# A change to a kernel

A Trainium2 kernel in Tile for eight cores. Each change is traced through the code before it is run; then its result is given, and at the end why.

## The inputs

From the reference program:

~~~python
D_MODEL = 1024
BATCH = 1
SEQ = 512
DEPTH = 2
HEAD_DIM = 64
N_SB_HEADS = 12
SB_WIDTH = N_SB_HEADS * HEAD_DIM
N_MEM_HEADS = 4
MEM_WIDTH = N_MEM_HEADS * HEAD_DIM
MEM_TOKENS = 256
MIX_WIDTH = SB_WIDTH + MEM_WIDTH
POOL_WINDOWS = (2, 4, 8, 16)
N_POOL_GROUPS = len(POOL_WINDOWS)
POOL_WIDTH = SB_WIDTH
POOL_GROUP = POOL_WIDTH // N_POOL_GROUPS
D_FF = -(-8 * D_MODEL // (3 * 256)) * 256
SB_BLOCK = 128
N_A_LAYERS = DEPTH // 2
N_B_LAYERS = DEPTH - N_A_LAYERS
EPS = 1e-6
kernel_name = "yoco_pool_stickbreak_hybrid"
_drawn_inputs = setup_float32
def setup_float32(seed: int = 0) -> dict:
    key = jax.random.key(0)
    ks = jax.random.split(key, 24)
    f32 = jnp.float32
    out_gain = (2.0 * DEPTH) ** -0.5
    def w(k, shape, fan_in, gain=1.0):
        return jax.random.normal(k, shape, f32) * (gain * fan_in ** -0.5)
    def g(k, shape):
        return 1.0 + 0.05 * jax.random.normal(k, shape, f32)
    na, nb = N_A_LAYERS, N_B_LAYERS
    return {
        "x": jax.random.normal(ks[0], (BATCH, SEQ, D_MODEL), f32),
        "mem": jax.random.normal(ks[1], (BATCH, MEM_TOKENS, D_MODEL), f32),
        "mem_norm": g(ks[2], (D_MODEL,)),
        "a_norm_mix": g(ks[3], (na, D_MODEL)),
        "a_w_in": w(ks[4], (na, D_MODEL, MIX_WIDTH), D_MODEL),
        "a_w_group": w(ks[5], (na, N_POOL_GROUPS, POOL_GROUP, POOL_GROUP), POOL_GROUP),
        "a_scale": g(ks[6], (na, POOL_WIDTH)),
        "a_w_mem_kv": w(ks[7], (na, D_MODEL, 2 * MEM_WIDTH), D_MODEL),
        "a_w_out": w(ks[8], (na, MIX_WIDTH, D_MODEL), MIX_WIDTH, out_gain),
        "a_norm_ffn": g(ks[9], (na, D_MODEL)),
        "a_w_gu": w(ks[10], (na, D_MODEL, 2 * D_FF), D_MODEL),
        "a_w_down": w(ks[11], (na, D_FF, D_MODEL), D_FF, out_gain),
        "kv_norm": g(ks[12], (D_MODEL,)),
        "w_kv": w(ks[13], (D_MODEL, 2 * SB_WIDTH), D_MODEL),
        "b_norm_mix": g(ks[14], (nb, D_MODEL)),
        "b_w_q": w(ks[15], (nb, D_MODEL, MIX_WIDTH), D_MODEL),
        "b_w_mem_kv": w(ks[16], (nb, D_MODEL, 2 * MEM_WIDTH), D_MODEL),
        "b_w_out": w(ks[17], (nb, MIX_WIDTH, D_MODEL), MIX_WIDTH, out_gain),
        "b_norm_ffn": g(ks[18], (nb, D_MODEL)),
        "b_w_gu": w(ks[19], (nb, D_MODEL, 2 * D_FF), D_MODEL),
        "b_w_down": w(ks[20], (nb, D_FF, D_MODEL), D_FF, out_gain),
        "final_norm": g(ks[21], (D_MODEL,)),
    }
def setup_float32(seed=0):
    import zlib
    import numpy as np
    out = dict(_drawn_inputs(seed))
    spreads = {}
    factors = {'mem_norm': 8.0,
     'a_norm_mix': 3.14,
     'a_scale': 2.838,
     'a_norm_ffn': 2.81,
     'kv_norm': 4.167,
     'b_norm_mix': 8.0,
     'b_norm_ffn': 3.206}
    for name, (base, spread) in spreads.items():
        noise = np.random.default_rng([zlib.crc32(name.encode()), seed]).standard_normal(out[name].shape)
        drawn = base * np.exp(spread * noise) if base else spread * noise
        out[name] = __import__('jax').numpy.asarray(drawn.astype(out[name].dtype))
    for name, factor in factors.items():
        out[name] = (out[name] * factor).astype(out[name].dtype)
    return out
def setup_inputs():
    return {k: jnp.asarray(v).astype(jnp.bfloat16) for k, v in setup_float32(0).items()}
~~~

## The kernel

This version passes the check below.

~~~python
import numpy as np
import ml_dtypes
from concourse import mybir
import concourse.bass as bass
BF = mybir.dt.bfloat16
F32 = mybir.dt.float32
HF = mybir.dt.float16
ALU = mybir.AluOpType
ACT = mybir.ActivationFunctionType
AXL = mybir.AxisListType
ALL = [list(range(8))]
AX = ("core_a", "core_b", "hbm")
EPS = 1e-6
NEG = -30000.0
FT = (128, 128, 96)
def input_shard_spec():
    return {"a_w_down": (None, AX, None), "b_w_down": (None, AX, None)}
def _tables():
    bf = ml_dtypes.bfloat16
    common = np.zeros((128, 512), np.float32)
    i = np.arange(128)
    common[:, 0:128] = np.eye(128)
    common[:, 128:256] = -(i[:, None] > i[None, :]).astype(np.float32)
    common[:, 256:384] = -1.0
    common[:, 384:512] = 1.0
    band = np.zeros((8, 128, 400), np.float32)
    mask = np.zeros((8, 128, 16), np.float32)
    for c in range(8):
        g, half = c // 2, c % 2
        w = 2 ** (g + 1)
        t = np.arange(256)
        pos = t + 256 * half
        cnt = np.minimum(pos + 1, w)
        full = np.zeros((272, 256), np.float32)
        for tt in range(256):
            for d in range(w):
                src = tt - d
                if pos[tt] - d >= 0:
                    full[src + 16, tt] += 1.0 / cnt[tt]
            full[tt + 16, tt] -= 1.0
        band[c, :, 0:256] = full[16:144]
        band[c, :, 256:384] = full[144:272, 128:256]
        band[c, 0:16, 384:400] = full[0:16, 0:16]
        q = 16 * c + np.arange(16)
        mask[c] = np.where(i[:, None] < q[None, :], 0.0, NEG)
    return common.astype(bf), band.astype(bf), mask.astype(bf)
def kernel(tc, ins, outs):
    nc = tc.nc
    common_np, band_np, mask_np = _tables()
    common_d = nc.inline_tensor(common_np, name="tbl_common")
    band_d = nc.inline_tensor(band_np, name="tbl_band")
    mask_d = nc.inline_tensor(mask_np, name="tbl_mask")
    V, S, PE, G = nc.vector, nc.scalar, nc.tensor, nc.gpsimd
    def after(dma, inst):
        if inst is not None:
            tc.add_manual_dep(
                dma.ins,
                inst.ins.name,
                mybir.DependencyInfo(mybir.DependencyClass.Sync, mybir.DependencyReason.DATA),
                reason="hold a load back",
            )
    with (
        tc.sbuf_pool(name="wts", bufs=1) as wp,
        tc.sbuf_pool(name="act", bufs=1) as ap,
        tc.sbuf_pool(name="tmp", bufs=2) as tp,
        tc.psum_pool(name="pb", bufs=6) as pb,
        tc.psum_pool(name="psm", bufs=2) as psm,
    ):
        S.preload_act_table_set("natural_log_exp_and_others")
        pid = nc.sync.partition_id()
        grp = pid // 2
        half = pid % 2
        ld = nc.sync.dma_start
        com = wp.tile([128, 512], BF, name="com")
        ident, tri = com[:, 0:128], com[:, 128:256]
        nones, ones = com[:, 256:384], com[:, 384:512]
        vt = wp.tile([64, 128], BF, name="vt")
        V.memset(vt[:], 0.0)
        vecs = ["a_norm_ffn", "kv_norm", "b_norm_mix", "b_norm_ffn", "final_norm"]
        fgb = wp.tile([128, 16], BF, name="fgb")
        x = ins["x"][0]
        front = wp.tile([128, 8192], BF, name="front", tag="wq")
        xt = [front[:, 1024 * t : 1024 * t + 1024] for t in range(2)]
        mt = [front[:, 2048 + 1024 * t : 3072 + 1024 * t] for t in range(2)]
        wkvm = front[:, 4096:6144].rearrange("p (k a n) -> p k a n", k=8, a=4)
        halo = front[0:16, 6144:7168]
        xe = front[0:64, 7168:8192]
        front2 = wp.tile([128, 8192], BF, name="front2", tag="wo")
        win = front2[:, 0:2560].rearrange("p (k n) -> p k n", k=8)
        woa = front2[:, 2560:4608].rearrange("p (t n) -> p t n", t=2)
        wg = wp.tile([96, 2, 192], BF, name="wg")
        band = wp.tile([128, 400], BF, name="band")
        mask = wp.tile([128, 16], BF, name="mask")
        gu = {}
        wd = {}
        pk = lambda w: w.rearrange("(p k) n -> p k n", k=8)
        kp = lambda w: w.rearrange("(k p) n -> p k n", p=128)
        row = lambda nm: ins[nm] if len(ins[nm].shape) == 1 else ins[nm][0]
        ld2 = nc.scalar.dma_start
        ld2(out=com[:], in_=common_d[:, :])
        for t in range(2):
            ld(out=xt[t], in_=x[bass.ds(half * 256 + 128 * t, 128), :])
        ld(out=halo, in_=x[bass.ds(half * 240, 16), :])
        for n, nm in enumerate(("mem_norm", "a_norm_mix")):
            ld2(out=fgb[:, 8 * n : 8 * n + 8], in_=row(nm).rearrange("(p k) -> p k", k=8))
        def load_mem_w(nm, o):
            src = pk(ins[f"{nm}_w_mem_kv"][0])
            for j in range(2):
                ld(out=wkvm[:, :, o + j, :], in_=src[:, :, bass.ds(grp * 64 + 256 * j, 64)])
        for t in range(2):
            off = half * 128 if t == 0 else 128 - half * 128
            ld(out=mt[t], in_=ins["mem"][0, bass.ds(off, 128), :])
        ld(out=win[:, :, 0:64], in_=pk(ins["a_w_in"][0])[:, :, bass.ds(grp * 64 + 768, 64)])
        ld(out=win[:, :, 64:320], in_=pk(ins["a_w_in"][0])[:, :, bass.ds(grp * 192, 256)])
        load_mem_w("a", 0)
        ld(out=band[:], in_=band_d[bass.ds(pid, 1), :, :].rearrange("o p n -> (o p) n"))
        ld(out=wg[:], in_=ins["a_w_group"][0, bass.ds(grp, 1), :, :].rearrange("o (t p) n -> p (o t) n", p=96))
        ld(out=vt[40:41, :], in_=ins["a_scale"][:, bass.ds(grp * 192, 128)])
        ld(out=vt[41:42, 0:64], in_=ins["a_scale"][:, bass.ds(grp * 192 + 128, 64)])
        for n, nm in enumerate(vecs):
            ld(out=vt[8 * n : 8 * n + 8, :], in_=row(nm).rearrange("(k p) -> k p", p=128))
        wo_src = ins["a_w_out"][0]
        ld(out=woa[:, 0, :], in_=wo_src[bass.ds(grp * 192, 128), :])
        ld(out=woa[0:64, 1, :], in_=wo_src[bass.ds(grp * 192 + 128, 64), :])
        ld(out=woa[64:128, 1, :], in_=wo_src[bass.ds(grp * 64 + 768, 64), :])
        for kb in range(4):
            ld(out=xe[16 * kb : 16 * kb + 16, :], in_=x[bass.ds(pid * 16 + 128 * kb, 16), :])
        def load_up(nm, dep=None, dep2=None):
            gu[nm] = wp.tile([128, 8, 2, 352], BF, name=f"gu{nm}")
            src = ins[f"{nm}_w_gu"][0].rearrange("(k p) (t n) -> p k t n", p=128, t=2)
            for k in range(8):
                after(ld(out=gu[nm][:, k], in_=src[:, k, :, bass.ds(pid * 352, 352)]), dep if k < 4 else dep2)
        def load_down(nm, dep):
            wd[nm] = wp.tile([128, 3, 1024], BF, name=f"wd{nm}")
            ds = ins[f"{nm}_w_down"][0]
            after(ld(out=wd[nm][:, 0:2, :], in_=ds[0:256, :].rearrange("(j p) n -> p j n", p=128)), dep)
            after(ld(out=wd[nm][0:96, 2, :], in_=ds[256:352, :]), dep)
        load_mem_w("b", 2)
        load_up("a")
        ld(out=mask[:], in_=mask_d[bass.ds(pid, 1), :, :].rearrange("o p n -> (o p) n"))
        id16 = wp.tile([128, 128], HF, name="id16")
        G.tensor_copy(id16[:], ident)
        eps = wp.tile([128, 1], F32, name="eps")
        V.memset(eps[:], EPS)
        fg = wp.tile([128, 16], F32, name="fg")
        V.tensor_copy(fg[:], fgb[:])
        bc = lambda a, shape: a.unsqueeze(len(a.shape)).to_broadcast(shape)
        stat = ap.tile([128, 5], F32, name="stat")
        rst = ap.tile([128, 5], F32, name="rst")
        xT = ap.tile([128, 8, 256], HF, name="xT", tag="drecv0")
        mT = ap.tile([128, 8, 256], HF, name="mT", tag="drecv1")
        hT = ap.tile([128, 8, 16], HF, name="hT")
        def rms_rows(src, rows, col):
            junk = tp.tile([128, 1024], BF, name="junk", bufs=1)
            S.activation(junk[0:rows], src, ACT.Square, accum_out=stat[0:rows, col : col + 1])
            S.activation(rst[0:rows, col : col + 1], stat[0:rows, col : col + 1], ACT.Ln, bias=eps[0:rows], scale=1.0 / 1024)
            S.activation(rst[0:rows, col : col + 1], rst[0:rows, col : col + 1], ACT.Exp, scale=-0.5)
        def flip(src, rows):
            ps = pb.tile([128, 8, rows], BF, name="big")
            sv = src.rearrange("p (j k) -> p k j", k=8)
            for k in range(8):
                PE.transpose(ps[:, k, :], sv[:, k, :], ident[0:rows, 0:rows])
            return ps
        eng = mybir.EngineType
        region = tc.manual_schedule(engines={eng.PE, eng.Activation, eng.DVE})
        region.__enter__()
        def scaled(dst, ps, col, rows):
            V.tensor_tensor(dst, ps[:], bc(fg[:, col : col + 8], [128, 8, rows]), op=ALU.mult)
        zeros = front2[:, 4608:5120]
        V.memset(zeros, 0.0)
        def warm(n, cols=512):
            ps = pb.tile([128, 512], F32, name="big")
            for _ in range(n):
                PE.matmul(ps[:, 0:cols], zeros[:, 0:128], zeros[:, 0:cols], start=True, stop=True)
        warm(6)
        for t in range(2):
            ps = flip(xt[t], 128)
            scaled(xT[:, :, 128 * t : 128 * t + 128], ps, 8, 128)
            rms_rows(xt[t], 128, t)
        ps = flip(halo, 16)
        V.tensor_tensor(hT[:], ps[:], bc(fg[:, 8:16], [128, 8, 16]), op=ALU.mult)
        rms_rows(halo, 16, 4)
        for t in range(2):
            ps = flip(mt[t], 128)
            scaled(mT[:, :, 128 * t : 128 * t + 128], ps, 0, 128)
        rms_rows(mt[0], 128, 2)
        warm(3)
        def mem_kv(dst, o, pool, nm, t):
            ps = pool.tile([128, 128], F32, name=nm)
            for k in range(8):
                PE.matmul(
                    ps[:], mT[:, k, 128 * t : 128 * t + 128], wkvm[:, k, o : o + 2].rearrange("p a b -> p (a b)"),
                    start=k == 0, stop=k == 7,
                )
            S.activation(dst[:, t, :], ps[:], ACT.Copy, scale=rst[:, 2 + t : 3 + t])
        u = []
        kvs = ap.tile([128, 2, 128], HF, name="kvs")
        kTa = ap.tile([64, 256], HF, name="kTa")
        qT = ap.tile([64, 256], HF, name="qT")
        def project(src, rows, t, col, c0):
            ps = pb.tile([rows, 256], F32, name="big")
            for k in range(8):
                PE.matmul(ps[:, c0:256], src[:, k, :], win[:, k, c0:256], start=k == 0, stop=k == 7)
            ut = ap.tile([rows, 256], HF, name=f"u{t}")
            S.activation(ut[:, c0:256], ps[:, c0:256], ACT.Copy, scale=rst[0:rows, col : col + 1])
            u.append(ut)
        project(xT[:, :, 0:128], 128, 0, 0, 0)
        project(xT[:, :, 128:256], 128, 1, 1, 0)
        project(hT[:], 16, 2, 4, 64)
        rms_rows(mt[1], 128, 3)
        for t in range(2):
            mem_kv(kvs, 0, pb, "big", t)
            ps = psm.tile([64, 128], HF, name="sm")
            PE.transpose(ps[:], u[t][:, 0:64], id16[:])
            V.tensor_copy(qT[:, 128 * t : 128 * t + 128], ps[:])
        ps = psm.tile([64, 256], HF, name="sm")
        for t in range(2):
            PE.transpose(ps[:, 128 * t : 128 * t + 128], kvs[:, t, 0:64], id16[:])
        V.tensor_copy(kTa[:], ps[:])
        vps = psm.tile([128, 64], BF, name="sm")
        PE.transpose(vps[:], vt[:], ident[0:64, 0:64])
        gains = wp.tile([128, 64], F32, name="gains")
        V.tensor_copy(gains[:], vps[:])
        gain = {n: gains[:, 8 * j : 8 * j + 8] for j, n in enumerate(vecs)}
        slab = ap.tile([128, 2, 256], HF, name="slab")
        prT = ap.tile([128, 2, 256], HF, name="prT")
        sview = lambda a: a.rearrange("p (s b i) -> p s b i", b=2, s=8)
        pview = lambda a: a.rearrange("p (b s i) -> p s b i", b=2, s=8)
        class Softmax:
            def __init__(self, ps, scale):
                self.ps, self.scale = ps, scale
                self.mx = tp.tile([128, 1], F32, name="mx")
                self.nb = tp.tile([128, 1], F32, name="nb")
                V.tensor_reduce(self.mx[:], ps, axis=AXL.X, op=ALU.max)
                V.tensor_scalar(self.nb[:], self.mx[:], -scale, None, op0=ALU.mult)
            def exp(self):
                self.sm = tp.tile([128, 1], F32, name="smx")
                self.e = tp.tile([128, 256], F32, name="esm")
                S.activation(self.e[:], self.ps, ACT.Exp, bias=self.nb[:], scale=self.scale, accum_out=self.sm[:])
            def div(self):
                rs = tp.tile([128, 1], F32, name="rsx")
                pn = tp.tile([128, 256], HF, name="pn")
                V.reciprocal(rs[:], self.sm[:])
                V.tensor_scalar(pn[:], self.e[:], rs[:], None, op0=ALU.mult)
                return pn
        soft = []
        for t in range(2):
            ps = pb.tile([128, 256], F32, name="big")
            PE.matmul(ps[:], qT[:, 128 * t : 128 * t + 128], kTa[:], start=True, stop=True)
            soft.append(Softmax(ps[:], 0.125))
            soft[t].exp()
        pT = ap.tile([96, 2, 256], HF, name="pooledT")
        for c in range(2):
            sl = slice(64 + 96 * c, 160 + 96 * c)
            ps = pb.tile([96, 256], F32, name="big")
            PE.matmul(ps[:], u[0][:, sl], band[:, 0:256], start=True, stop=False)
            PE.matmul(ps[:, 128:256], u[1][:, sl], band[:, 256:384], start=False, stop=False)
            PE.matmul(ps[:, 0:16], u[2][:, sl], band[0:16, 384:400], start=False, stop=True)
            S.activation(pT[:, c, :], ps[:], ACT.Copy)
        pns = [soft[t].div() for t in range(2)]
        warm(2)
        for t in range(2):
            pt = psm.tile([128, 2, 128], HF, name="sm")
            for j in range(2):
                PE.transpose(pt[:, j, :], pns[t][:, 128 * j : 128 * j + 128], id16[:])
            V.tensor_copy(prT[:, :, 128 * t : 128 * t + 128], pt[:])
        for t, (d0, dn) in enumerate(((0, 128), (128, 64))):
            ps = pb.tile([dn, 256], F32, name="big")
            for c in range(2):
                PE.matmul(ps[:], wg[:, c, d0 : d0 + dn], pT[:, c, :], start=c == 0, stop=c == 1)
            S.activation(sview(slab[0:dn, t]), pview(ps[:]), ACT.Copy, scale=gains[0:dn, 40 + t : 41 + t])
        warm(2, 256)
        ps_mem = psm.tile([128, 256], F32, name="sm")
        for j in range(2):
            PE.matmul(ps_mem[64:128, :], kvs[:, j, 64:128], prT[:, j, :], start=j == 0, stop=j == 1)
        V.tensor_copy(sview(slab[64:128, 1]), pview(ps_mem[64:128, :]))
        xsend = ap.tile([128, 8, 8, 32], HF, name="xsend", tag="dsend0")
        pss = [pb.tile([128, 2, 256], F32, name="big") for _ in range(4)]
        for t in range(2):
            for m in range(8):
                PE.matmul(
                    pss[m // 2][:, m % 2, :], woa[:, t, 128 * m : 128 * m + 128], slab[:, t, :],
                    start=t == 0 and m % 2 == 0, stop=t == 1, skip_group_check=True,
                )
        def evac_send(dst, ps, m):
            o = dst[:, :, m : m + 2, :].rearrange("p s m t -> p m s t")
            i = ps.rearrange("p m (s t) -> p m s t", s=8)
            if m % 4 == 0:
                S.activation(o, i, ACT.Copy)
            else:
                V.tensor_copy(o, i)
        for m in range(0, 8, 2):
            evac_send(xsend, pss[m // 2], m)
        warm(12, 384)
        xrecv = ap.tile([128, 8, 256], HF, name="xrecv")
        with tc.collective(replica_groups=ALL, shared_outs=[xrecv[:]], sems=1, stream="M") as cc:
            inc = cc.remote_dma_broadcast_einops(
                xrecv[:], xsend.rearrange("p s m t -> p s (m t)"), remote_sem=cc.sems[0], rearrange="R p S f -> S p R f"
            )
            cc.wait_inc(cc.sems[0], inc, acquire=[xrecv[:]])
        def split(xn, nm):
            hi = ap.tile([128, 256], BF, name=f"hi{nm}", tag=f"hi{nm[-1]}")
            lo = ap.tile([128, 256], HF, name=f"lo{nm}", tag=f"lo{nm[-1]}")
            xf = xn.rearrange("p a b -> p (a b)")
            V.tensor_copy(hi[:], xf)
            V.tensor_tensor(lo[:], xf, hi[:], op=ALU.subtract)
            return hi, lo
        class Norm:
            def __init__(self, s, ps_x, gs, nm, dt=HF, keep=True):
                self.s, self.ps, self.gs, self.nm, self.dt = s, ps_x, gs, nm, dt
                self.sq = tp.tile([128, 8, 32], BF, name="sq")
                S.activation(self.sq[:], ps_x[:], ACT.Square)
                self.xg = []
                for j, g in enumerate(gs):
                    xg = tp.tile([128, 8, 32], F32, name=f"xg{j}{s}", bufs=1)
                    V.tensor_tensor(xg[:], ps_x[:], bc(gain[g], [128, 8, 32]), op=ALU.mult)
                    self.xg.append(xg)
                if keep:
                    self.xn = tp.tile([128, 8, 32], F32, name=f"xn{s}", bufs=1)
                    V.tensor_copy(self.xn[:], ps_x[:])
            def rstd(self):
                ps = psm.tile([128, 32], F32, name="sm")
                for k in range(8):
                    PE.matmul(ps[:], ones, self.sq[:, k, :], start=k == 0, stop=k == 7)
                self.r = tp.tile([128, 32], F32, name=f"r{self.s}")
                S.activation(self.r[:], ps[:], ACT.Ln, bias=eps[:], scale=1.0 / 1024)
                S.activation(self.r[:], self.r[:], ACT.Exp, scale=-0.5)
            def out(self):
                res = []
                for j, xg in enumerate(self.xg):
                    h = tp.tile([128, 8, 32], self.dt, name=f"h{self.s}{j}{self.nm}", tag=f"h{self.s}{j}")
                    V.tensor_tensor(h[:], xg[:], self.r.unsqueeze(1).to_broadcast([128, 8, 32]), op=ALU.mult)
                    res.append(h)
                return res
            def parts(self):
                return split(self.xn, f"{self.nm}{self.s}")
        def proj(ps_out, w, kslice, rhs_of_k, first):
            for k in range(8):
                mm = PE.matmul(ps_out, w[:, k, kslice], rhs_of_k(k), start=first and k == 0, stop=k == 7, skip_group_check=True)
            return mm
        def gather_h(s, h, nm):
            dst = ap.tile([128, 8, 256], HF, name=f"hall{nm}{s}", tag=f"hall{s}")
            with tc.collective(replica_groups=ALL, shared_outs=[dst[:]], sems=1, stream=s) as cc:
                inc = cc.remote_dma_broadcast_einops(
                    dst[:], h.rearrange("p k t -> p (k t)"), remote_sem=cc.sems[0], repeat="R p f -> S p R f"
                )
                cc.wait_inc(cc.sems[0], inc, acquire=[dst[:]])
            return dst
        def ffn_up(s, nm):
            actT = acts[s] = ap.tile([128, 3, 256], HF, name=f"actT{nm}{s}", tag=f"actT{s}")
            hv = hall[s].rearrange("p r (k t) -> p r k t", k=8)
            last = None
            for j, sz in enumerate(FT):
                ps = pb.tile([128, 2, 256], F32, name="big")
                for t in range(2):
                    for k in range(8):
                        mm = PE.matmul(
                            ps[0:sz, t, :], gu[nm][:, k, t, 128 * j : 128 * j + sz], hv[:, :, k, :],
                            start=k == 0 and t == 0, stop=k == 7, skip_group_check=True,
                        )
                        marks.setdefault(f"gu{nm}{s}", mm)
                    if t == 0:
                        yield
                marks[f"gu{nm}{s}{j}"] = mm
                e = tp.tile([128, 256], F32, name=f"e{s}")
                V.tensor_scalar(e[0:sz], ps[0:sz, 0, :], -40.0, None, op0=ALU.max)
                if last:
                    V.tensor_tensor(*last, op=ALU.mult)
                for f, kw in ((ACT.Exp, {"scale": -1.0}), (ACT.Ln, {"bias": 1.0}), (ACT.Exp, {"scale": -1.0})):
                    S.activation(e[0:sz], e[0:sz], f, **kw)
                g = tp.tile([128, 256], F32, name=f"g{s}")
                V.tensor_copy(g[0:sz], ps[0:sz, 0, :])
                V.tensor_tensor(g[0:sz], g[0:sz], ps[0:sz, 1, :], op=ALU.mult)
                last = (actT[0:sz, j, :], e[0:sz], g[0:sz])
                yield
            V.tensor_tensor(*last, op=ALU.mult)
            yield
        def ffn_down(s, nm):
            actT = acts[s]
            dsend = ap.tile([128, 8, 8, 32], HF, name=f"dsend{nm}{s}", tag=f"dsend{s}")
            pss = []
            def mm(m, j):
                sz = FT[j]
                PE.matmul(
                    pss[m // 2][:, m % 2, :], wd[nm][0:sz, j, 128 * m : 128 * m + 128], actT[0:sz, j, :],
                    start=j == 0 and m % 2 == 0, stop=j == 2, skip_group_check=True,
                )
            for m in range(8):
                if m % 2 == 0:
                    pss.append(pb.tile([128, 2, 256], F32, name="big"))
                for j in range(2):
                    mm(m, j)
                if m == 3:
                    yield
            yield
            for m in range(0, 8, 2):
                mm(m, 2)
                mm(m + 1, 2)
                evac_send(dsend, pss[m // 2], m)
            drecv[s] = ap.tile([128, 8, 256], HF, name=f"drecv{nm}{s}", tag=f"drecv{s}")
            with tc.collective(replica_groups=ALL, shared_outs=[drecv[s][:]], sems=1, stream=s) as cc:
                inc = cc.remote_dma_broadcast_einops(
                    drecv[s][:], dsend.rearrange("p s m t -> p s (m t)"), remote_sem=cc.sems[0], rearrange="R p S f -> S p R f"
                )
                cc.wait_inc(cc.sems[0], inc, acquire=[drecv[s][:]])
            yield
        def flat(t):
            return t.rearrange("p a b -> p (a b)")
        def fold(s, parts, res):
            ps = psm.tile([128, 8, 32], F32, name="sm")
            terms = [res[0][:], res[1][:]] + parts
            for n, t in enumerate(terms):
                mm = PE.matmul(flat(ps), id16[:] if t.dtype == HF else ident, t, start=n == 0, stop=n == len(terms) - 1)
            return ps, mm
        marks, xres, hall, drecv, acts = {}, {}, {}, {}, {}
        def stage_a(s):
            ps = psm.tile([128, 8, 32], F32, name="sm")
            for n in range(4):
                PE.matmul(flat(ps), id16[:], xrecv[:, 2 * n + s, :], start=n == 0, stop=False, skip_group_check=True)
            own = slice(32 * s, 32 * s + 32)
            for k in range(8):
                mm = PE.matmul(
                    ps[:, k, :], xe[own, 128 * k : 128 * k + 128], ident[own, own], start=False, stop=k == 7, skip_group_check=True
                )
            marks[f"x1{s}"] = mm
            yield
            n = Norm(s, ps, ["a_norm_ffn"], "A")
            n.rstd()
            yield
            (h,) = n.out()
            hall[s] = gather_h(s, h, "A")
            xres[s] = n.parts()
            yield
        wkv = wp.tile([128, 8, 1536], BF, name="wkv")
        wq = wp.tile([128, 8, 1024], BF, name="wq", tag="wq")
        wob = wp.tile([128, 8, 1024], BF, name="wob", tag="wo")
        qbd, qmb = [], []
        for s in range(2):
            t_ = ap.tile([128, 6, 2, 2, 16], HF, name=f"qbd{s}")
            V.memset(t_[:], 0.0)
            qbd.append(t_)
            t_ = ap.tile([128, 2, 2, 32], HF, name=f"qmb{s}")
            V.memset(t_[:], 0.0)
            qmb.append(t_)
        kall, vall, oBs = {}, {}, {}
        def stage_c(s):
            ps, marks[f"x2{s}"] = fold(s, [drecv[s][:, r, :] for r in range(8)], xres[s])
            n = Norm(s, ps, ["kv_norm", "b_norm_mix"], "B")
            yield
            n.rstd()
            yield
            hk, hq = n.out()
            yield
            ps = psm.tile([128, 6, 32], F32, name="sm")
            for m in range(6):
                proj(ps[:, m, :], wkv, slice(128 * m, 128 * m + 128), lambda k: hk[:, k, :], True)
            ks = ap.tile([128, 16, 2, 6], HF, name=f"ks{s}")
            S.activation(ks.rearrange("p i b m -> p m b i"), ps.rearrange("p m (b i) -> p m b i", b=2), ACT.Copy)
            kall[s] = ap.tile([128, 8, 192], HF, name=f"kall{s}")
            with tc.collective(replica_groups=ALL, shared_outs=[kall[s][:]], sems=1, stream=s) as cc:
                inc = cc.remote_dma_broadcast_einops(
                    kall[s][:], ks.rearrange("p i b m -> p (i b m)"), remote_sem=cc.sems[0], repeat="R p f -> S p R f"
                )
                cc.wait_inc(cc.sems[0], inc, acquire=[kall[s][:]])
            yield
            ps = psm.tile([128, 6, 32], F32, name="sm")
            for m in range(6):
                marks[f"v{s}"] = proj(ps[:, m, :], wkv, slice(768 + 128 * m, 896 + 128 * m), lambda k: hk[:, k, :], True)
            vT = tp.tile([128, 6, 32], HF, name=f"vT{s}")
            S.activation(vT[:], ps[:], ACT.Copy)
            yield
            ps = psm.tile([128, 8, 32], F32, name="sm")
            for m in range(8):
                marks[f"q{s}"] = proj(ps[:, m, :], wq, slice(128 * m, 128 * m + 128), lambda k: hq[:, k, :], True)
                if m == 2:
                    pv = psm.tile([32, 768], HF, name="sm")
                    for m2 in range(6):
                        PE.transpose(pv[:, 128 * m2 : 128 * m2 + 128], vT[:, m2, :], id16[:])
                    vs = ap.tile([32, 768], HF, name=f"vs{s}")
                    V.tensor_copy(vs[:], pv[:])
                    for b in range(2):
                        vall[2 * s + b] = ap.tile([128, 768], HF, name=f"vall{2 * s + b}")
                    with tc.collective(replica_groups=ALL, shared_outs=[vall[2 * s][:], vall[2 * s + 1][:]], sems=1, stream=s) as cc:
                        inc = 0
                        for b in range(2):
                            inc += cc.remote_dma_broadcast_einops(
                                vall[2 * s + b][:], vs[16 * b : 16 * b + 16, :], remote_sem=cc.sems[0], repeat="R p f -> S (R p) f"
                            )
                        cc.wait_inc(cc.sems[0], inc, acquire=[vall[2 * s][:], vall[2 * s + 1][:]])
                    yield
            for h in range(2):
                pp = slice(64 * h, 64 * h + 64)
                V.tensor_scalar(
                    qbd[s][pp, :, :, h, :], ps[pp, 0:6, :].rearrange("p m (b i) -> p m b i", b=2), 0.125, None, op0=ALU.mult
                )
                V.tensor_copy(qmb[s][pp, :, h, :], ps[pp, 6:8, :])
            xres[s] = n.parts()
            yield
        def stage_m(s):
            oBs[s] = oB = ap.tile([128, 8, 32], HF, name=f"oB{s}")
            ps = psm.tile([128, 256], F32, name="sm")
            for pr in range(2):
                PE.matmul(
                    ps[64 * pr : 64 * pr + 64, :], qmb[s][:, pr].rearrange("p a b -> p (a b)"), kTB[:, pr, :], start=True, stop=True
                )
            sf = Softmax(ps[:], 0.125)
            sf.exp()
            yield
            pn = sf.div()
            yield
            pt = psm.tile([128, 2, 128], HF, name="sm")
            for j in range(2):
                PE.transpose(pt[:, j, :], pn[:, 128 * j : 128 * j + 128], id16[:])
            pmT = tp.tile([128, 2, 128], HF, name=f"pmT{s}")
            V.tensor_copy(pmT[:], pt[:])
            yield
            ps = psm.tile([128, 2, 64], F32, name="sm")
            for pr in range(2):
                for j in range(2):
                    PE.matmul(
                        ps[:, pr, :], vB[:, j, 2 * pr : 2 * pr + 2, :].rearrange("p a b -> p (a b)"), pmT[:, j, 64 * pr : 64 * pr + 64],
                        start=j == 0, stop=j == 1,
                    )
            for h in range(2):
                pp = slice(64 * h, 64 * h + 64)
                V.tensor_copy(oB[pp, 6:8, :], ps[pp, :, 32 * h : 32 * h + 32])
            yield
        f2 = lambda a: a.rearrange("p a b c -> p (a b c)")
        def stage_d(s):
            nkb = 2 * s + 2
            zs, sps, spbs, ws = {}, {}, {}, {}
            order = list(range(nkb)) if s == 0 else [0, 1, 2, 3]
            for kb in order:
                b0 = 1 if kb == nkb - 1 else 0
                nb = 2 - b0
                z = pb.tile([128, 6, nb, 32], F32, name="big")
                kv4 = kall[kb // 2].rearrange("p r (i b m) -> p (r i) b m", m=6, b=2)
                for pr in range(6):
                    mm = PE.matmul(
                        z[:, pr].rearrange("p a b -> p (a b)"),
                        kv4[:, :, kb % 2, pr],
                        qbd[s][:, pr, b0:2].rearrange("p a b c -> p (a b c)"),
                        start=pr == 0, stop=True, skip_group_check=True,
                    )
                marks[f"z{s}{kb}"] = mm
                if kb >= 2 * s:
                    PE.matmul(
                        z[:, :, 0, :], ident, mexp.rearrange("p a b c -> p a (b c)"), start=False, stop=True, skip_group_check=True
                    )
                zs[kb] = z
                sp = tp.tile([128, 6, nb, 32], F32, name=f"sp{kb}", bufs=1)
                V.tensor_scalar(sp[:], z[:], 40.0, None, op0=ALU.min)
                S.activation(sp[:], sp[:], ACT.Exp)
                S.activation(sp[:], sp[:], ACT.Ln, bias=1.0)
                sps[kb] = sp
                yield
            for kb in order:
                sp = sps[kb]
                spb = tp.tile(list(zs[kb].shape), BF, name=f"spb{kb}", bufs=1)
                V.tensor_tensor(sp[:], sp[:], zs[kb][:], op=ALU.max)
                G.tensor_copy(spb[:], sp[:])
                spbs[kb] = spb
                yield
            for kb in reversed(order):
                z = zs[kb]
                PE.matmul(f2(z[:]), tri, f2(spbs[kb][:]), start=False, stop=True, skip_group_check=True)
                for k2 in range(kb + 1, nkb):
                    if k2 == nkb - 1:
                        PE.matmul(z[:, :, 1, :], nones, spbs[k2][:, :, 0, :], start=False, stop=True, skip_group_check=True)
                    else:
                        PE.matmul(f2(z[:]), nones, f2(spbs[k2][:]), start=False, stop=True, skip_group_check=True)
                V.tensor_tensor(sps[kb][:], z[:], sps[kb][:], op=ALU.subtract)
                w = tp.tile(list(z.shape), BF, name=f"w{kb}", bufs=1)
                S.activation(w[:], sps[kb][:], ACT.Exp)
                ws[kb] = w
                yield
            ops = psm.tile([128, 6, 2, 32], F32, name="sm")
            first = True
            for kb in reversed(order):
                b0 = 1 if kb == nkb - 1 else 0
                for pr in range(6):
                    mm = PE.matmul(
                        ops[:, pr, b0:2, :].rearrange("p a b -> p (a b)"),
                        vall[kb][:, 128 * pr : 128 * pr + 128],
                        ws[kb][:, pr].rearrange("p a b -> p (a b)"),
                        start=first, stop=kb == 0, skip_group_check=True,
                    )
                    first = False
            marks[f"pv{s}"] = mm
            oB = oBs[s]
            for h in range(2):
                pp = slice(64 * h, 64 * h + 64)
                o, i = oB[pp, 0:6, :].rearrange("p m (b i) -> p m b i", b=2), ops[pp, :, :, 16 * h : 16 * h + 16]
                V.tensor_copy(o, i)
            yield
        def stage_e(s):
            ps = psm.tile([128, 8, 32], F32, name="sm")
            for n, t in enumerate(xres[s]):
                PE.matmul(flat(ps), id16[:] if t.dtype == HF else ident, t[:], start=n == 0, stop=False, skip_group_check=True)
            for m in range(8):
                proj(ps[:, m, :], wob, slice(128 * m, 128 * m + 128), lambda k: oBs[s][:, k, :], False)
            n = Norm(s, ps, ["b_norm_ffn"], "C")
            yield
            n.rstd()
            yield
            (h,) = n.out()
            hall[s] = gather_h(s, h, "B")
            xres[s] = n.parts()
            yield
        def stage_g(s):
            ps, _ = fold(s, [drecv[s][:, r, :] for r in range(8)], xres[s])
            n = Norm(s, ps, ["final_norm"], "D", BF, False)
            yield
            n.rstd()
            (y,) = n.out()
            yield
            ps = psm.tile([32, 1024], BF, name="sm")
            for k in range(8):
                PE.transpose(ps[:, 128 * k : 128 * k + 128], y[:, k, :], ident)
            yo = ap.tile([32, 1024], BF, name=f"yo{s}")
            V.tensor_copy(yo[:], ps[:])
            ya = ap.tile([128, 2, 1024], BF, name=f"ya{s}", tag=f"hall{s}")
            with tc.collective(replica_groups=ALL, shared_outs=[ya[:]], sems=1, stream=s) as cc:
                inc = 0
                for b in range(2):
                    inc += cc.remote_dma_broadcast_einops(
                        ya[:, b, :], yo[16 * b : 16 * b + 16, :], remote_sem=cc.sems[0], repeat="R p f -> S (R p) f"
                    )
                cc.wait_inc(cc.sems[0], inc, acquire=[ya[:]])
            for b in range(2):
                kb = 2 * s + b
                ld(out=outs[0][0, 128 * kb : 128 * kb + 128, :], in_=ya[:, b, :])
            yield
        def chain(*gens):
            for g in gens:
                yield from g()
        runs = {}
        def go(seq):
            for nm in seq.split():
                if nm not in runs:
                    kind, st = nm[:-1], int(nm[-1])
                    make = {
                        "a": stage_a, "c": stage_c, "m": stage_m, "d": stage_d, "e": stage_e, "g": stage_g,
                        "upa": lambda s: ffn_up(s, "a"), "upb": lambda s: ffn_up(s, "b"),
                        "dna": lambda s: ffn_down(s, "a"), "dnb": lambda s: ffn_down(s, "b"),
                    }
                    runs[nm] = make[kind](st)
                next(runs[nm])
        go("a0")
        load_down("a", marks["x10"])
        go("a1")
        go("a0")
        warm(2, 256)
        go("a0 a1")
        mkvb = ap.tile([128, 1, 128], HF, name="mkvb")
        mem_kv(mkvb, 2, pb, "big", 0)
        warm(2, 256)
        go("a1")
        mkv_all = ap.tile([128, 8, 128], HF, name="mkv_all")
        with tc.collective(replica_groups=ALL, shared_outs=[mkv_all[:]], sems=1, stream="M") as cc:
            inc = cc.remote_dma_broadcast_einops(
                mkv_all[:], mkvb.rearrange("p a b -> p (a b)"), remote_sem=cc.sems[0], repeat="R p f -> S p R f"
            )
            cc.wait_inc(cc.sems[0], inc, acquire=[mkv_all[:]])
        go("upa0 upa0")
        for k in range(0, 8, 2):
            after(ld(out=wkv[:, k : k + 2, :], in_=kp(ins["w_kv"])[:, k : k + 2, :]), marks["gua0"])
        go("upa0 upa0 upa0 upa0 upa1 upa0 dna0 dna0 dna0 upa1")
        kTB = ap.tile([128, 2, 256], HF, name="kTB")
        kks = []
        mv = mkv_all.rearrange("p (g h) c -> p g h c", h=2)
        for pr in range(2):
            kk = tp.tile([128, 2, 2, 64], HF, name="kk")
            V.tensor_copy(kk.rearrange("p t g c -> p g t c"), mv[:, 2 * pr : 2 * pr + 2, :, 0:64])
            kks.append(kk)
        vB = ap.tile([128, 2, 4, 64], HF, name="vB")
        for t in range(2):
            V.tensor_copy(vB[:, t], mv[:, :, t, 64:128])
        mexp = ap.tile([128, 6, 2, 16], BF, name="mexp")
        V.tensor_copy(mexp.rearrange("p a b c -> p (a b) c"), mask.unsqueeze(1).to_broadcast([128, 12, 16]))
        go("upa1 upa1")
        def load_rows(dst, src, k, n, mark):
            after(ld(out=dst[:, k : k + n, :], in_=kp(src)[:, k : k + n, :]), marks[mark])
        ps = psm.tile([128, 2, 256], HF, name="sm")
        for pr in range(2):
            for t in range(2):
                PE.transpose(ps[:, pr, 128 * t : 128 * t + 128], kks[pr][:, t].rearrange("p g c -> p (g c)"), id16[:])
        V.tensor_copy(kTB[:], ps[:])
        load_rows(wq, ins["b_w_q"][0], 0, 4, "gua11")
        go("c0")
        load_rows(wq, ins["b_w_q"][0], 4, 4, "x20")
        go("upa1 c0 c0 upa1 c0 upa1 c0 c0 c0 d0 d0 dna1 dna1 d0 d0 dna1 m0 d0 d0 m0")
        for k, mark in ((0, "v0"), (2, "q0"), (4, "z00"), (6, "z01")):
            load_rows(wob, ins["b_w_out"][0], k, 2, mark)
        go("m0 m0 d0 e0 c1 e0 c1 e0 c1 c1 c1 c1")
        load_up("b", marks["pv0"], marks["x21"])
        load_down("b", marks["v1"])
        go("c1 d1 d1 m1 d1 d1 m1 upb0 upb0 m1 d1 d1 m1 upb0 d1 d1 upb0 d1 d1 d1 d1 upb0 d1 e1 upb0 e1 upb0 e1")
        go("dnb0 dnb0 dnb0 upb1 upb1 upb1 upb1 upb1 g0 upb1 g0 dnb1 dnb1 upb1 g0 dnb1 g1 g1 g1")
        region.__exit__(None, None, None)
~~~

## The check

Each version is built for the chip and then run in the instruction-level simulator with its race detector on. The run must end, and the outputs must be finite and agree with the reference within bounds. A version can fail by a data race, a semaphore race, a deadlock, NaN or inf, wrong values, a read of memory that it has not written, or a refusal by the build. The simulator fills memory that was never written with NaN and refuses most reads of bytes that still belong to an earlier tile. Tile gives a tile its slot at its first write; tiles of one tag take their slots in the order in which the code first writes them, while other ready work may be reordered; a deadlock over slots is found when the kernel is built.

## Change 1, to the kernel above

~~~diff
--- before.py
+++ after.py
@@ -137,6 +137,10 @@
             after(ld(out=wd[nm][0:96, 2, :], in_=ds[256:352, :]), dep)
         load_mem_w("b", 2)
         load_up("a")
+        wkv = wp.tile([128, 8, 1536], BF, name="wkv")
+        def load_rows(dst, src, k, n, dep=None):
+            after(ld(out=dst[:, k : k + n, :], in_=kp(src)[:, k : k + n, :]), dep)
+        load_rows(wkv, ins["w_kv"], 0, 2)
         ld(out=mask[:], in_=mask_d[bass.ds(pid, 1), :, :].rearrange("o p n -> (o p) n"))
         id16 = wp.tile([128, 128], HF, name="id16")
         G.tensor_copy(id16[:], ident)
@@ -168,11 +172,12 @@
             V.tensor_tensor(dst, ps[:], bc(fg[:, col : col + 8], [128, 8, rows]), op=ALU.mult)
         zeros = front2[:, 4608:5120]
         V.memset(zeros, 0.0)
-        def warm(n, cols=512):
+        def warm(n, cols=512, src=None):
             ps = pb.tile([128, 512], F32, name="big")
+            src = com if src is None else src
             for _ in range(n):
-                PE.matmul(ps[:, 0:cols], zeros[:, 0:128], zeros[:, 0:cols], start=True, stop=True)
-        warm(6)
+                PE.matmul(ps[:, 0:cols], src[:, 0:128], src[:, 0:cols], start=True, stop=True)
+        warm(6, 512, zeros)
         for t in range(2):
             ps = flip(xt[t], 128)
             scaled(xT[:, :, 128 * t : 128 * t + 128], ps, 8, 128)
@@ -249,6 +254,7 @@
             PE.matmul(ps[:], qT[:, 128 * t : 128 * t + 128], kTa[:], start=True, stop=True)
             soft.append(Softmax(ps[:], 0.125))
             soft[t].exp()
+        warm(3)
         pT = ap.tile([96, 2, 256], HF, name="pooledT")
         for c in range(2):
             sl = slice(64 + 96 * c, 160 + 96 * c)
@@ -258,7 +264,7 @@
             PE.matmul(ps[:, 0:16], u[2][:, sl], band[0:16, 384:400], start=False, stop=True)
             S.activation(pT[:, c, :], ps[:], ACT.Copy)
         pns = [soft[t].div() for t in range(2)]
-        warm(2)
+        warm(3)
         for t in range(2):
             pt = psm.tile([128, 2, 128], HF, name="sm")
             for j in range(2):
@@ -269,7 +275,7 @@
             for c in range(2):
                 PE.matmul(ps[:], wg[:, c, d0 : d0 + dn], pT[:, c, :], start=c == 0, stop=c == 1)
             S.activation(sview(slab[0:dn, t]), pview(ps[:]), ACT.Copy, scale=gains[0:dn, 40 + t : 41 + t])
-        warm(2, 256)
+        warm(3)
         ps_mem = psm.tile([128, 256], F32, name="sm")
         for j in range(2):
             PE.matmul(ps_mem[64:128, :], kvs[:, j, 64:128], prT[:, j, :], start=j == 0, stop=j == 1)
@@ -291,7 +297,7 @@
                 V.tensor_copy(o, i)
         for m in range(0, 8, 2):
             evac_send(xsend, pss[m // 2], m)
-        warm(12, 384)
+        warm(14)
         xrecv = ap.tile([128, 8, 256], HF, name="xrecv")
         with tc.collective(replica_groups=ALL, shared_outs=[xrecv[:]], sems=1, stream="M") as cc:
             inc = cc.remote_dma_broadcast_einops(
@@ -431,7 +437,6 @@
             hall[s] = gather_h(s, h, "A")
             xres[s] = n.parts()
             yield
-        wkv = wp.tile([128, 8, 1536], BF, name="wkv")
         wq = wp.tile([128, 8, 1024], BF, name="wq", tag="wq")
         wob = wp.tile([128, 8, 1024], BF, name="wob", tag="wo")
         qbd, qmb = [], []
@@ -445,6 +450,7 @@
         kall, vall, oBs = {}, {}, {}
         def stage_c(s):
             ps, marks[f"x2{s}"] = fold(s, [drecv[s][:, r, :] for r in range(8)], xres[s])
+            yield
             n = Norm(s, ps, ["kv_norm", "b_norm_mix"], "B")
             yield
             n.rstd()
@@ -614,11 +620,16 @@
             n.rstd()
             (y,) = n.out()
             yield
-            ps = psm.tile([32, 1024], BF, name="sm")
-            for k in range(8):
-                PE.transpose(ps[:, 128 * k : 128 * k + 128], y[:, k, :], ident)
             yo = ap.tile([32, 1024], BF, name=f"yo{s}")
-            V.tensor_copy(yo[:], ps[:])
+            for h in range(2):
+                ps = psm.tile([32, 512], BF, name="sm")
+                for k in range(4):
+                    PE.transpose(ps[:, 128 * k : 128 * k + 128], y[:, 4 * h + k, :], ident)
+                o = yo[:, 512 * h : 512 * h + 512]
+                if h:
+                    S.activation(o, ps[:], ACT.Copy)
+                else:
+                    V.tensor_copy(o, ps[:])
             ya = ap.tile([128, 2, 1024], BF, name=f"ya{s}", tag=f"hall{s}")
             with tc.collective(replica_groups=ALL, shared_outs=[ya[:]], sems=1, stream=s) as cc:
                 inc = 0
@@ -637,6 +648,9 @@
         runs = {}
         def go(seq):
             for nm in seq.split():
+                if nm[0] == "w":
+                    warm(int(nm[1:]))
+                    continue
                 if nm not in runs:
                     kind, st = nm[:-1], int(nm[-1])
                     make = {
@@ -647,14 +661,15 @@
                     runs[nm] = make[kind](st)
                 next(runs[nm])
         go("a0")
-        load_down("a", marks["x10"])
+        load_rows(wkv, ins["w_kv"], 2, 2, marks["x10"])
         go("a1")
         go("a0")
         warm(2, 256)
         go("a0 a1")
         mkvb = ap.tile([128, 1, 128], HF, name="mkvb")
         mem_kv(mkvb, 2, pb, "big", 0)
-        warm(2, 256)
+        warm(3)
+        warm(3)
         go("a1")
         mkv_all = ap.tile([128, 8, 128], HF, name="mkv_all")
         with tc.collective(replica_groups=ALL, shared_outs=[mkv_all[:]], sems=1, stream="M") as cc:
@@ -663,8 +678,10 @@
             )
             cc.wait_inc(cc.sems[0], inc, acquire=[mkv_all[:]])
         go("upa0 upa0")
-        for k in range(0, 8, 2):
-            after(ld(out=wkv[:, k : k + 2, :], in_=kp(ins["w_kv"])[:, k : k + 2, :]), marks["gua0"])
+        load_down("a", marks["gua0"])
+        load_rows(wkv, ins["w_kv"], 4, 2, marks["gua0"])
+        load_rows(wkv, ins["w_kv"], 6, 2, marks["gua0"])
+        load_rows(wq, ins["b_w_q"][0], 0, 2, marks["gua0"])
         go("upa0 upa0 upa0 upa0 upa1 upa0 dna0 dna0 dna0 upa1")
         kTB = ap.tile([128, 2, 256], HF, name="kTB")
         kks = []
@@ -679,22 +696,21 @@
         mexp = ap.tile([128, 6, 2, 16], BF, name="mexp")
         V.tensor_copy(mexp.rearrange("p a b c -> p (a b) c"), mask.unsqueeze(1).to_broadcast([128, 12, 16]))
         go("upa1 upa1")
-        def load_rows(dst, src, k, n, mark):
-            after(ld(out=dst[:, k : k + n, :], in_=kp(src)[:, k : k + n, :]), marks[mark])
         ps = psm.tile([128, 2, 256], HF, name="sm")
         for pr in range(2):
             for t in range(2):
                 PE.transpose(ps[:, pr, 128 * t : 128 * t + 128], kks[pr][:, t].rearrange("p g c -> p (g c)"), id16[:])
         V.tensor_copy(kTB[:], ps[:])
-        load_rows(wq, ins["b_w_q"][0], 0, 4, "gua11")
+        load_rows(wq, ins["b_w_q"][0], 2, 2, marks["gua11"])
         go("c0")
-        load_rows(wq, ins["b_w_q"][0], 4, 4, "x20")
-        go("upa1 c0 c0 upa1 c0 upa1 c0 c0 c0 d0 d0 dna1 dna1 d0 d0 dna1 m0 d0 d0 m0")
+        load_rows(wq, ins["b_w_q"][0], 4, 2, marks["x20"])
+        load_rows(wq, ins["b_w_q"][0], 6, 2, marks["x20"])
+        go("c0 upa1 c0 c0 upa1 c0 upa1 c0 c0 c0 d0 d0 dna1 dna1 d0 d0 dna1 m0 d0 w2 d0 m0")
         for k, mark in ((0, "v0"), (2, "q0"), (4, "z00"), (6, "z01")):
-            load_rows(wob, ins["b_w_out"][0], k, 2, mark)
-        go("m0 m0 d0 e0 c1 e0 c1 e0 c1 c1 c1 c1")
+            load_rows(wob, ins["b_w_out"][0], k, 2, marks[mark])
+        go("m0 w2 m0 d0 e0 c1 e0 c1 e0 c1 c1 c1 c1 c1")
         load_up("b", marks["pv0"], marks["x21"])
         load_down("b", marks["v1"])
         go("c1 d1 d1 m1 d1 d1 m1 upb0 upb0 m1 d1 d1 m1 upb0 d1 d1 upb0 d1 d1 d1 d1 upb0 d1 e1 upb0 e1 upb0 e1")
-        go("dnb0 dnb0 dnb0 upb1 upb1 upb1 upb1 upb1 g0 upb1 g0 dnb1 dnb1 upb1 g0 dnb1 g1 g1 g1")
+        go("dnb0 dnb0 dnb0 upb1 upb1 upb1 upb1 upb1 upb1 dnb1 dnb1 upb1 dnb1 g0 g0 g0 w3 g1 g1 g1")
         region.__exit__(None, None, None)
~~~

### Trace

**Step 1. The hunks in order.**
- `wkv` moves up. `load_rows` is now defined early and takes an instruction instead of a mark name. Rows 0:2 of `wkv` load with no dependency.
- `warm` takes `src`, default `com` [128,512]; only the first call passes `zeros`. Its PSUM tag is `big` (6 banks).
- A `warm(3)` is added after the softmax exps. Other counts become 3, 3, 14 and 3+3.
- `stage_c` gains a `yield` between `fold` and `Norm`; the fold tile is tag `sm` (2 banks).
- `stage_g` makes two [32,512] transposed halves. ACT evacuates the second.
- `go` accepts `wN`.
- `load_down("a")` moves from mark `x10` to `gua0`. `wkv` and `wq` rows load in pairs.
- The `go` strings change: one more `c0` and one more `c1`, `w2` twice, `w3` once, and `g0` after `dnb1`.

**Step 2. Names and coverage of the weights.**
`kp`, `ld`, `after` and `wp` all exist before the new `load_rows`.

For `wkv`, row 0 has no dependency, row 2 is on `x10`, and rows 4 and 6 are on `gua0`. Two rows each cover 0..7, and all are emitted before `c0` reads `wkv` in its fifth trip.

For `wq`, row 0 is on `gua0`, row 2 on `gua11`, and rows 4 and 6 on `x20`, again 0..7. The reader is the q projection, which starts in the seventh trip of `c0`.

`marks["x10"]` is set by the first `go("a0")`. `gua0` comes from the `setdefault` in the first `upa0`, with two `upa0` trips run before the loads. `gua11` needs the fourth `upa1`: two run in the long string and two in `go("upa1 upa1")`, so it exists. No KeyError arises.

`wd["a"]` is filled after `go("upa0 upa0")`, and the first `dna0` is in the next string, so the name is there.

**Step 3. Does the earlier first write of `wq` overwrite `front`?**
`front` and `wq` share tag `wq` with one slot. The first write to `wq` is now `load_rows(wq, ins["b_w_q"][0], 0, 2, marks["gua0"])`.

The last readers of `front` are `xe` in the first trips of `a0` and `a1`, and `wkvm` in `mem_kv(mkvb, 2, pb, "big", 0)`. All are emitted before `upa0`, and the ACT and PE reads of `xt`, `mt` and `halo` are older. Tile's release of `front` waits on its accessors, none of which comes after this load or waits on it. That leaves neither an overwrite nor a cycle.

`wkv` has its own tag, so its early first write meets no older tile. The tile sizes are unchanged.

**Step 4. `com` as the operand of `warm`.**
`com[:, 0:128]` is stationary and `com[:, 0:cols]` moving, with cols at most 512. The output is 512 fp32, one 2 KiB bank.

`com` is bf16 with finite table values, loaded whole by `ld2(out=com[:], in_=common_d[:, :])`, and never rewritten.

Could a late `w2` read `zeros` after `wob` took the `wo` slot? The late calls go through the default `com`, and `zeros` is used only by the first call, far before `wob` loads. The switch actually removes that hazard.

**Step 5. Banks of tag `big` at the new warms.**
A warm tile has only PE writes and frees after them, so the question is whether six live tiles already exist whose readers come later.
- After `soft[t].exp()`: both score tiles have their readers emitted already.
- `warm(14)`: the four `pss` tiles are evacuated just above.
- `warm(3); warm(3)`: the ACT copy in `mem_kv` is already emitted.
- "d0 d0 dna1 dna1 d0 d0 dna1 m0 d0 w2 d0": after two `d0`, two z tiles are live, and two `dna1` trips add four, making six. The third `dna1` evacuates the four. The fifth `d0` finishes z of block 1, so at `w2` one z is live plus the warm.
- "m0 w2 m0": the sixth `d0` finished z of block 0, so no tile is live there.
- `w3`: the `dnb1` tiles are evacuated.

The count never exceeds six, and each slot's releasing reader is earlier in the fixed order.

**Step 6. Trips of `stage_c`.**
Its yields are now fold, Norm, rstd, out, k, v, q at m==2, and end: eight.

`c0` runs 1 + 1 + 2 + 1 + 3 = 8 times. `c1` runs 1 + 1 + 5 = 7, then 1 in the following string, 8 in all. There is no StopIteration and no unfinished tail. `x21` (first trip) and `v1` (sixth) exist at `load_up("b", ...)` and `load_down("b", ...)`.

The other generators: `upa1` 4+3=7, `d0` 6+1=7, `m0` 2+2=4. All match their yields.

**Step 7. Does the fold tile, held over the new yield, starve tag `sm`?**
For s=0, only load calls lie between the first two trips.

For s=1, the order is e0, c1, e0, c1. The first `e0` emits all of Norm's reads of its tile. The first `c1` takes the second slot and holds it. The second `e0` takes one for `rstd`, reusing the `e0` tile whose readers are already emitted, and Ln frees it. The next `c1` emits the Norm reads of the held tile. Two are live at most.

The one-buffer tags `xg` and `xn` carry s, so `e0` and `c1` do not meet there. `sq` has two buffers: `e0` reads its own in `rstd` before Norm of `c1` writes another.

**Step 8. `stage_g`.**
Each half writes 4 × 128 bf16 columns, 1 KiB in one bank. `y[:, 4 * h + k, :]` covers 0..7, and the destination `yo` columns 512h..512h+511 match the old layout.

The ACT copy reads bf16 PSUM and writes SBUF; the Trainium skill lets ScalarE read PSUM in any dtype at element alignment. The two halves are separate tiles in separate banks, so the DVE read of one and the PE or ACT work on the other do not share a bank. `yo` has two writers on disjoint columns, and the send reads both through Tile's tracking.

**Step 9. The last string.**
`upb1` runs six, then `dnb1 dnb1`, then the seventh. The sixth trip includes `if last`, which writes `actT` part 1, and the first two `dnb1` trips read parts 0 and 1 only. The third `dnb1` reads part 2 after the seventh `upb1`.

`drecv0` waits for the later `g0` in its own tag; `drecv1` is another tag. `ya0` takes the slot of `hall0`, last read by `upb0`; `ya1` takes `hall1`, last read by `upb1`. Both are finished earlier in the text.

Collectives are issued in the order dnb0, dnb1, g0, g1, identical on every core, and none waits on a later one.

**Step 10. Can a held load block the DMA queue in a cycle?**
On the sync queue the `x10` load follows only front loads, and x10 depends on those and on `xrecv`. The `gua0` loads follow the M collective in the text. The first `upa0` needs `gua` and `hall0`, both earlier. The `wd` load on `gua0` is needed only by the later `dna0` and `dna1`. The chain runs forward.

**Step 11. Weighing.**
No fault was found. The riskiest new access is the early DMA into `wq` over `front`. It is closed by `mem_kv(mkvb, 2, pb, "big", 0)`, the last reader, being emitted before `go("upa0 upa0")` and before that load. Arithmetic of the result is unchanged. The forecast is that the version passes.

Verdict before the run: it passes the check (chance of passing: 92 in 100).

### Result

The version passed the check.

## Why change 1 passed

A near version deadlocked:

~~~text
concourse.bass_interp.DeadlockException: Deadlock detected!
Tile wob_446 (needed by I-1116, InstDMACopy from kernel.py::142) is waiting for a slot of tag 'wo' of pool 'wts' (bufs=1); all of that tag's slots are held by front2_117.
If the tiles on a line above must be live at the same time, raise bufs= for their tag or give some of them another tag.
Core 0, ins I-1153, InstMatmult from kernel.py::344 deadlocked waiting for instruction I-1116, InstDMACopy from kernel.py::142 to complete in instruction I-1153
Core 0, ins I-1154, InstMatmult from kernel.py::344 deadlocked waiting for instruction I-1116, InstDMACopy from kernel.py::142 to complete in instruction I-1154
[cut]
~~~

From that version to this one:

~~~diff
--- before.py
+++ after.py
@@ -173,9 +173,10 @@
         zeros = front2[:, 4608:5120]
         V.memset(zeros, 0.0)
-        def warm(n, cols=512):
+        def warm(n, cols=512, src=None):
             ps = pb.tile([128, 512], F32, name="big")
+            src = com if src is None else src
             for _ in range(n):
-                PE.matmul(ps[:, 0:cols], zeros[:, 0:128], zeros[:, 0:cols], start=True, stop=True)
-        warm(6)
+                PE.matmul(ps[:, 0:cols], src[:, 0:128], src[:, 0:cols], start=True, stop=True)
+        warm(6, 512, zeros)
         for t in range(2):
             ps = flip(xt[t], 128)
~~~

The easiest place to break is tag `wo` of pool `wts`, which has one slot shared by `front2` and `wob`. `zeros = front2[:, 4608:5120]` is part of `front2`, so each `warm` that reads `zeros` keeps that slot held.

The change adds late calls: `w2` in "m0 w2 m0", emitted after the `wob` loads, and `w3` after the last `g0`. The rule comes from how tiles are held: a slot is freed only when every access to its tile is done, and PE follows the written order inside `tc.manual_schedule`.

The lines that keep it right are `src = com if src is None else src` and `warm(6, 512, zeros)`. Every late warm reads `com`, which has its own tag, and `front2` ends long before the `wob` loads.

The near version's `warm` read `zeros` everywhere. Its message says `wob_446`, needed by load I-1116, waits for tag 'wo' held by `front2_117`, and matmul I-1153 waits for I-1116. Only `proj(ps[:, m, :], wob, ...)` in `stage_e` reads `wob`, so those matmuls are its. The later `w3` closes the cycle: it stands behind `stage_e` on PE, yet `front2` cannot be freed before it. The `w2` after the loads but before `e0` would only delay the load (not run alone).

On a chip. No chip run of this version is shown, and a pass in the simulator leaves that open.

The trace in hindsight. The forecast was right. Step 4 decided it, by checking that late calls use `com` and `zeros` is left to the first call. It framed the danger as "read `zeros` after `wob` took the `wo` slot"; the message shows instead that `front2` still held the slot, so `wob` could not take it. The step did not follow `w3` to that cycle, and step 11 ranked `wq` over `front` as riskiest.

Step 10 is false in "follows only front loads": before the `x10` load, `ld` also fills `front2`, `band`, `wg`, `vt`, `gu`, `mask` and `wkv` rows 0:2. Nor does `x10` depend on all the loads ahead of it: `gu`, `mask` and those `wkv` rows do not feed it. Its conclusion stands.

The recounted trips agree: `c0` 8, `c1` 8, `upa1` 7, `d0` 7, `m0` 4. The pass settles the slot doubts over `sm`, `big` and `wq`: a deadlock over slots is found when the kernel is built.

To carry over. When a change adds late uses of a helper that reads a view of a tile, check whether a later tile shares that tile's only slot, and whether the added use stands behind a reader of the later tile on the same engine.
